# A change to a kernel

A Trainium2 kernel in Tile. Each change is traced through the code before it is run; then its result is given, and at the end why.

## The inputs

From the reference program:

~~~python
D_MODEL = 1024
BATCH = 1
SEQ = 1024
DEPTH = 1
DEC_BATCH = 8
DEC_SEQ = 1
PAST_LEN = 8192
PAGE_SIZE = 128
RET_HEADS = 4
RET_DK = 128
RET_DV = 256
RET_QK = RET_HEADS * RET_DK
RET_V = RET_HEADS * RET_DV
GDN_HEADS = 8
GDN_DK = 128
GDN_DV = 128
GDN_QK = GDN_HEADS * GDN_DK
GDN_V = GDN_HEADS * GDN_DV
CONV_W = 4
CONV_CH = 2 * GDN_QK + GDN_V
CHUNK = 64
N_MEM = 256
X_HEADS = 4
X_HD = D_MODEL // X_HEADS
D_FF = ((8 * D_MODEL + 3 * 256 - 1) // (3 * 256)) * 256
ROPE_BASE = 10000.0
EPS = 1e-6
IN_SIZES = (RET_QK, RET_QK, RET_V, RET_V, CONV_CH, GDN_V, GDN_HEADS, GDN_HEADS, D_MODEL, D_MODEL)
D_IN = RET_QK * 2 + RET_V * 2 + CONV_CH + GDN_V + 2 * GDN_HEADS + 2 * D_MODEL
kernel_name = 'hybrid_retention_gdn_memxattn_step'
_first_inputs = setup_inputs
~~~

The reference program's inputs, by name, type and shape:

~~~text
x_prompt: float32 [1, 1024, 1024]
x_sample: float32 [8, 1, 1024]
state_ret: float32 [1, 8, 4, 128, 256]
state_gdn: float32 [1, 8, 8, 128, 128]
state_conv: float32 [1, 8, 3, 3072]
cache_mem_k: float32 [1, 8, 256, 4, 256]
cache_mem_v: float32 [1, 8, 256, 4, 256]
mem_prompt: float32 [1, 256, 1024]
norm_mix_g: float32 [1, 1024]
w_in: float32 [1, 1024, 9232]
ret_gn_g: float32 [1, 1024]
w_branch_a: float32 [1, 1024, 1024]
gdn_conv_w: float32 [1, 4, 3072]
gdn_a_log: float32 [1, 8]
gdn_dt_bias: float32 [1, 8]
gdn_norm_g: float32 [1, 128]
w_branch_b: float32 [1, 1024, 1024]
w_out: float32 [1, 1024, 1024]
norm_x_g: float32 [1, 1024]
mem_norm_g: float32 [1, 1024]
w_xq: float32 [1, 1024, 1024]
w_xk: float32 [1, 1024, 1024]
w_xv: float32 [1, 1024, 1024]
w_xo: float32 [1, 1024, 1024]
norm_ffn_g: float32 [1, 1024]
w_gate: float32 [1, 1024, 2816]
w_up: float32 [1, 1024, 2816]
w_down: float32 [1, 2816, 1024]
norm_final_g: float32 [1024]
~~~

## The kernel

This version passes the check below. Parts that the changes do not touch are left out, as marked.

~~~python
import math
from contextlib import ExitStack
import numpy as np
import concourse.bass as bass
import concourse.tile as tile
from concourse import mybir
F32 = mybir.dt.float32
F32R = mybir.dt.float32r
AF = mybir.ActivationFunctionType
ALU = mybir.AluOpType
AX = mybir.AxisListType
PSUM = bass.MemoryType.PSUM
DRAM = bass.MemoryType.DRAM
P = 128
T = 1024
NS = 8
NT = T + NS
D = 1024
KT = D // P
BLK = NT // 3
BLOCKS = [(0, BLK), (BLK, 2 * BLK), (2 * BLK, NT)]
NFF = 22
H = NT // 2
HALVES = [(0, H // 2), (H // 2, H)]
NK = NFF // 2
EPS = 1e-6
RH, RV = 4, 256
GH = 8
NCH = T // P
# ... lines 30 to 63 left out
def layout(i):
# ... lines 65 to 67 left out
    cst, rot, _, _ = constants()
# ... lines 69 to 87 left out
    w_down = a["w_down"][0].reshape(NFF // 2, 2, P, D).swapaxes(0, 1).reshape(NFF * P, D)
# ... lines 89 to 118 left out
def build(tc, io):
    nc = tc.nc
    ve, se, ge = nc.vector, nc.scalar, nc.gpsimd
# ... lines 122 to 131 left out
    _, _, GAM, GAMC = constants()
    dma = nc.sync.dma_start
    with ExitStack() as es:
        def pool(name, bufs=1, space=None, side=None, stack=es):
# ... lines 136 to 144 left out
        wp = pool("wp", 2)
        ev = pool("ev", 2)
        r1s = ExitStack()
        r1p = pool("r1p", 16, side="right", stack=r1s)
# ... lines 149 to 184 left out
        def r1tile(name, dt=F32R):
            return r1p.tile([P, NT], dt, name=name, tag="r1")
        def split(hi, lo, src, scale=None):
            if scale is None:
                se.activation(hi, src, AF.Copy)
                return ve.tensor_tensor(lo, src, hi.bitcast(F32), op=ALU.subtract)
            else:
                se.activation(hi, src, AF.Copy, scale=scale)
                ve.scalar_tensor_tensor(lo, src, scale, hi.bitcast(F32), op0=ALU.mult, op1=ALU.subtract)
# ... lines 194 to 201 left out
            return stage[-1].tile([P, KT, P], F32, name="wf", tag="wf", bufs=1)
        def wsplit(src, kt=KT, m=P):
            wf = staging()[:, :kt, :m]
            wl, wh = (wp.tile([P, KT, P], F32R, name=n, tag=n) for n in ("wl", "wh"))
            dma(out=wf, in_=src)
            se.activation(wh[:, :kt, :m], wf, AF.Copy)
            if wlo[0] is ge:
                pieces(4, wl[:, :kt, :m], wf, wh[:, :kt, :m].bitcast(F32), ALU.subtract)
            else:
                ve.tensor_tensor(wl[:, :kt, :m], wf, wh[:, :kt, :m].bitcast(F32), op=ALU.subtract)
# ... lines 212 to 234 left out
        def mm3(out, wh, wl, xh, xl, cols, kt, m=P, along=True):
# ... lines 236 to 242 left out
        def dense(src, xh, xl, evac, kt=KT, m=P, blocks=BLOCKS, ps=pd):
            wh, wl = wsplit(src, kt, m)
            for a, b in blocks:
                pt = ps()
                last = mm3(pt[:m, :b - a], wh, wl, xh, xl, slice(a, b), kt, m, ps is pd)
# ... lines 248 to 261 left out
        xh = [r1tile(f"x0h{k}") for k in range(KT)]
        xl = [r1tile(f"x0l{k}") for k in range(KT)]
# ... lines 264 to 288 left out
        def side_evac(tl, dst, silu=False, tanh=False, keep=None):
            def f(pt, a, b):
                n = b - a
                e = ev.tile([P, BLK], F32, name=f"ev{tl}", tag="ev")
                ve.tensor_tensor(e[:, :n], pt, rsB[:, a:b], op=ALU.mult)
                if silu:
                    th = ev.tile([P, BLK], F32, name=f"eth{tl}", tag="eth", bufs=1)
# ... lines 296 to 308 left out
        W = T + 4 * NS
        def gtile(tag, name, bufs=1, w=512):
# ... lines 311 to 314 left out
        def load_x(k):
            t = gtile("k", f"xs{k}", 2, NT) if k % 2 else ga.tile([P, W + 3], F32, name=f"xs{k}", tag="pre", bufs=2)
# ... lines 317 to 336 left out
        for k in range(KT):
            for a, b in [(0, NT)] if k else BLOCKS:
                split(xh[k][:, a:b], xl[k][:, a:b], xs[k][:, a:b], gains[:, G_MIX, k:k + 1])
            s = ga.tile([P, W], F32, name=f"xsq{k}", tag="cy")[:, :NT] if k % 2 else gtile("v", f"xsq{k}", 1, NT) if k else sq
# ... lines 341 to 351 left out
        for pt, f, m in zip(pts, (fa, fs), (16, P)):
            for p, (a, b) in zip(pt, BLOCKS):
                f(p[:m, :b - a], a, b)
        pt = pi("pab")
# ... lines 356 to 367 left out
        se.activation(tb, bbv, AF.Exp, scale=-1.0)
        ve.tensor_scalar(tb, tb, 1.0, None, op0=ALU.add)
# ... lines 370 to 372 left out
        se.activation(gg, gg, AF.Exp, scale=-1.0)
        se.activation(ea, adt[:, 0:8], AF.Exp)
        se.activation(gg, gg, AF.Ln, bias=c_one)
        ve.scalar_tensor_tensor(gg, u1, 0.0, gg, op0=ALU.max, op1=ALU.add)
        ve.scalar_tensor_tensor(gg, gg, -1.0, ea.unsqueeze(1).to_broadcast([P, 9, 8]), op0=ALU.mult, op1=ALU.mult)
        gt = small(GH, NCH)
        ve.tensor_copy(gt, gg[:, :8, :].rearrange("p c h -> p h c"))
# ... lines 380 to 382 left out
        gt2 = gt.rearrange("p h c -> p (h c)")
        pt = pi("pg")
# ... lines 385 to 390 left out
        ve.tensor_tensor(fl(ekh), gl, fl(gcum), op=ALU.subtract)
# ... lines 392 to 395 left out
        pt = pi("pgr")
# ... lines 397 to 414 left out
        ve.tensor_scalar(gg5, gg5, 0.5, None, op0=ALU.mult)
        qs, ks, vs, zs = (lp.tile([P, GH, NS], F32, name=n) for n in ("qs", "ks", "vs", "zs"))
        def conv_in(tl, name):
            pre = ga.tile([P, W + 3], F32, name=f"pre{name}", tag="pre", bufs=2)
# ... lines 419 to 431 left out
        def conv_silu(tl, pre, dst, name):
            ch = tl - T_GQ
            cy = ga.tile([P, W], F32, name=f"cy{name}", tag="cy", bufs=1)
            se.activation(cy, pre[:, 0:W], AF.Copy, scale=cw[:, ch, 0:1])
            for i in range(1, 4):
                ve.scalar_tensor_tensor(cy, pre[:, i:i + W], cw[:, ch, i:i + 1], cy, op0=ALU.mult, op1=ALU.add)
# ... lines 438 to 507 left out
        def gdn_back(h):
# ... lines 509 to 518 left out
            S = None
            for u in range(2):
                S, o = yield from gdn_chain(h, u, (*units[u][:2], *kv[u + 1], k, nb, Us[u]), S)
                late.setdefault(h, []).append(o)
            dma(out=io["o_sgdn"][h], in_=S)
            done.add(f"chain {h}")
        def gdn_decay(h, u):
            n = f"{h}_{u}"
            hc = slice(4 * u, 4 * u + 4)
# ... lines 528 to 531 left out
            pieces(2, v4(A), v4(qe), bcol(gcum[:, h, hc]), ALU.subtract)
# ... lines 533 to 537 left out
        def gdn_kk(h, u, k, A, sc8):
            n = f"{h}_{u}"
            hc = slice(4 * u, 4 * u + 4)
# ... lines 541 to 551 left out
            for c in range(4):
                s = slice(c * P, (c + 1) * P)
# ... lines 554 to 581 left out
        def gdn_solve32(h, As):
            scr = dr.tile([NCH, 4, 32, 32], F32, name=f"scr{h}")
            for u in range(2):
                for b in range(4):
                    s = slice(32 * b, 32 * b + 32)
# ... lines 587 to 602 left out
            U = gp.tile([P, NCH, 32], F32, name=f"U32{h}", tag="U32")
            dma(out=U, in_=xsc.rearrange("c p i -> p c i"))
            return U
        def gdn_inverses(h, units, U32):
            cc = lambda t, c: t[:, c * P:(c + 1) * P]
            sh = [P, 4, 4, 32]
            As, Us = [t[2] for t in units], [gtile("U", f"U{h}_{u}", 2) for u in range(2)]
# ... lines 610 to 617 left out
            for lv in range(2):
# ... lines 619 to 632 left out
                for u in range(2):
# ... lines 634 to 636 left out
                    ve.tensor_tensor(odd(Us[u])[:r], odd(Us[u])[:r], pt[:r, :256].rearrange("p (c g i) -> p c g i", c=4, g=2 - lv), op=ALU.subtract)
# ... lines 638 to 641 left out
        def gdn_chain(h, u, unit, S):
            qe, qk, kh, bv, k, nb, U = unit
            pot = po("pot")
            for c in range(4):
                s = slice(c * P, (c + 1) * P)
                R = bv[:, s]
                if S is not None:
                    pv = pst("pkS")[:, :P]
                    te.matmul(pv, lhsT=k[:, u * 512 + c * P:u * 512 + (c + 1) * P], rhs=S, start=True, stop=True)
# ... lines 651 to 654 left out
                te.matmul(pv, lhsT=U[:, s], rhs=R, start=True, stop=True)
                vn = gp.tile([P, P], F32, name=f"vn{h}_{u}_{c}", tag="vn", bufs=2)
                se.activation(vn, pv, AF.Copy)
                if S is not None:
                    te.matmul(pot[:, s], lhsT=S, rhs=qe[:, s], start=True, stop=False)
# ... lines 660 to 662 left out
                te.matmul(pot[:, s], lhsT=vn, rhs=qk[:, s], start=S is None, stop=True)
                Sn = gp.tile([P, P], F32, name=f"S{h}_{u}_{c}", tag="S", bufs=2)
                if S is None:
                    ve.tensor_copy(Sn, pS)
                else:
                    ve.scalar_tensor_tensor(Sn, S, egl[:, h, 4 * u + c:4 * u + c + 1], pS, op0=ALU.mult, op1=ALU.add)
                S = Sn
# ... lines 670 to 674 left out
            return S, oT
        def gdn_outs(h):
# ... lines 677 to 680 left out
            for u in n:
# ... lines 682 to 684 left out
                pieces(2, lo[u], rs[u], hi[u].bitcast(F32), ALU.subtract)
# ... lines 686 to 702 left out
        with tc.manual_schedule(engines={mybir.EngineType.PE}):
            for h in range(GH):
# ... lines 705 to 708 left out
                for i, n in enumerate("kqv"):
# ... lines 710 to 715 left out
                    elif n == "q":
                        side(T_RG + h, rgd[:, h], silu=True, keep=rgs[:, h])
                side(T_Z + h, zd[h], silu=True, keep=zs[:, h])
# ... lines 719 to 739 left out
        e1 = pool("e1", 2)
# ... lines 741 to 749 left out
        def rtile(tag, name, w, bufs=1):
            return rp.tile([P, w], F32, name=name, tag=tag, bufs=bufs)
        def group_norm(pl, o, n, mv, name):
            st6 = pl.tile([P, NCH, 6], F32, name=f"st{name}", tag="st6", bufs=2)
# ... lines 754 to 760 left out
        def swapped(w, t, r):
            for o, i in ((slice(0, 64), slice(64, P)), (slice(64, P), slice(0, 64))):
# ... lines 763 to 766 left out
        ve.tensor_tensor(qks, qkr4, rots[0], op=ALU.mult)
        ve.tensor_tensor(qks, qks, qkw, op=ALU.add)
        qrs, krs = qks[:, 0], qks[:, 1]
        def ret_qk(h, u):
            n = f"{h}_{u}"
            cs = slice(u * 512, u * 512 + 512)
# ... lines 773 to 787 left out
        def halves(tag, name, shape, bufs=1):
            return [rp.tile(shape, F32R, name=f"{name}{t}", tag=f"{tag}{t}", bufs=bufs) for t in "hl"]
        def ret_pre(h, u, qk, v):
# ... lines 791 to 801 left out
            ge.tensor_tensor(qs_[1], q, qs_[0].bitcast(F32), op=ALU.subtract)
# ... lines 803 to 809 left out
            ge.tensor_tensor(scs[1], sc_, scs[0].bitcast(F32), op=ALU.subtract)
# ... lines 811 to 820 left out
        def ret_state(h, u, pre, S):
# ... lines 822 to 824 left out
            S, Sp = S
            ot = rp.tile([P, 4, RV], F32, name=f"ot{n}", tag="ot")
            for c in (0, 2):
# ... lines 828 to 832 left out
                for i in range(2):
                    Sn = rtile("rS", f"rS{n}_{c + i}", RV, 2)
                    if S is None:
                        ve.tensor_copy(Sn, pS[:, i])
                    else:
                        ve.scalar_tensor_tensor(Sn, S, GAMC[h], pS[:, i], op0=ALU.mult, op1=ALU.add)
                    S = Sn
                    if u + c + i < 4:
                        Sps.append(halves("rS", f"rS{n}_{c + i}", [P, RV], 2))
                        split(*Sps[-1], S)
# ... lines 843 to 854 left out
            for c in range(4):
                ve.tensor_scalar(ot[:, c], ot[:, c], mv[:, c, 0:1], mv[:, c, 1:2], op0=ALU.subtract, op1=ALU.mult)
            return (S, Sp), ot
        def ret_out(h, u, ot):
            n = f"{h}_{u}"
            cs = slice(u * 512, u * 512 + 512)
# ... lines 861 to 885 left out
        def ret_states():
            for i, (h, u) in enumerate(units):
# ... lines 888 to 890 left out
                S, outs[i] = yield from ret_state(h, u, pre.pop(i), S if u else (None, None))
                if u:
                    dma(out=io["o_sret"][h], in_=S[0])
# ... lines 894 to 903 left out
        def stile(tag, name, shape, bufs=1):
# ... lines 905 to 909 left out
        ve.tensor_scalar(ksc, krs, SCL, None, op0=ALU.mult)
        dots = stile("dots", "dots", [NS, GH + RH])
        prod = e1.tile([P, BLK], F32, name="prod", tag="gt")[:, :(GH + RH) * NS].rearrange("p (h b) -> p h b", b=NS)
# ... lines 913 to 981 left out
        def gdn_sample(h, r):
# ... lines 983 to 997 left out
            ve.scalar_tensor_tensor(vn, pg[:NS], egs[:, h:h + 1], vr, op0=ALU.mult, op1=ALU.subtract)
# ... lines 999 to 1055 left out
        def ret_samples_out():
# ... lines 1057 to 1061 left out
            ve.tensor_tensor(oTr, oTr, both(mur), op=ALU.subtract)
# ... lines 1063 to 1080 left out
        sqa = e1.tile([P, BLK], F32, name="sqa", tag="gt")[:, :NMEM]
        def memory_in():
            yield "gdn samples"
            for k0 in (0, 4):
# ... lines 1085 to 1087 left out
                for k in range(k0, k0 + 4):
                    g = gains[:, G_MEM, k:k + 1]
                    ge.tensor_scalar(mhl[k], t[:, k - k0], g, None, op0=ALU.mult)
                    ve.scalar_tensor_tensor(mll[k], t[:, k - k0], g, mhl[k].bitcast(F32), op0=ALU.mult, op1=ALU.subtract)
# ... lines 1092 to 1099 left out
        def kv(m, w, val, ps=pd):
            def f(pt, a, b):
                e = ev.tile([P, BLK], F32, name=f"kv{m}", tag="ev")[:, :NMEM]
                ve.tensor_tensor(e, pt, rsm, op=ALU.mult)
                dma(out=io["o_vT" if val else "o_kT"][:, m], in_=e)
                if val:
# ... lines 1106 to 1108 left out
                    v2 = ev.tile([P, BLK], F32, name=f"ve{m}", tag="eth", bufs=1)[:, :NMEM].rearrange("p (j d) -> p j d", j=2)
# ... lines 1110 to 1112 left out
        def branch_b(m):
            def f(pt, a, b):
                n = b - a
                g = e1.tile([P, BLK], F32, name=f"tb{m}", tag="gt")
                dma(out=g[:, :n], in_=tbd[m][:, a:b])
                e = ev.tile([P, BLK], F32, name=f"mb{m}", tag="ev")
# ... lines 1119 to 1121 left out
        with tc.manual_schedule(engines={mybir.EngineType.PE}):
# ... lines 1123 to 1139 left out
            for k in range(KT):
# ... lines 1141 to 1145 left out
                hi, lo = split_in(bd[k], sb[:, 1, k], f"b{k}", r1tile, stile("si0", f"bf{k}", [P, T], 2))
# ... lines 1147 to 1179 left out
        def branch_a(m):
            gh[m], gl_[m] = r1tile(f"mgh{m}"), r1tile(f"mgl{m}")
            def f(pt, a, b):
                n = b - a
                g = e1.tile([P, BLK], F32, name=f"ta{m}", tag="gt")
                dma(out=g[:, :n], in_=tad[m][:, a:b])
                y = e2.tile([P, BLK], F32, name=f"my{m}", tag="my")
                dma(out=y[:, :n], in_=mbd[m][:, a:b])
                e = ev.tile([P, BLK], F32, name=f"ma{m}", tag="ev")
# ... lines 1189 to 1200 left out
        def residual(w, ih, il, old, new_d, gi, new, sq, name):
            oh, ol = [None] * KT, [None] * KT
            def one(m):
                oh[m], ol[m] = new(m)(f"{name}h{m}"), new(m)(f"{name}l{m}")
                def f(pt, a, b):
                    n = b - a
                    y = e2.tile([P, BLK], F32, name=f"xr{m}", tag="my")
                    dma(out=y[:, :n], in_=old(m)[:, a:b])
                    e = ev.tile([P, BLK], F32, name=f"xn{m}", tag="ev")
# ... lines 1210 to 1212 left out
                    q2 = e1.tile([P, BLK], F32, name=f"xq{m}", tag="gt")
# ... lines 1214 to 1229 left out
        def memory_split(name, src, lo):
            f, hi = r1tile(f"{name}f", F32)[:, :T], r1tile(f"{name}h")[:, :T]
# ... lines 1232 to 1238 left out
        def xtile(tag, name, shape, bufs=1):
# ... lines 1240 to 1250 left out
        def attn(h, q, tb):
            ph, pl = (xp.tile([P, 2, 512], F32R, name=f"P{n}{h}_{tb}", tag=f"P{n}", bufs=1) for n in "hl")
            prs = []
            for t2 in range(2):
                pt = pi("psc")
                for j in range(2):
                    c = slice(tb * 512 + t2 * 256 + j * P, tb * 512 + t2 * 256 + (j + 1) * P)
                    for d in range(2):
                        kk = 2 * h + d
                        n = slice((kk % 4) * NMEM, (kk % 4 + 1) * NMEM)
                        three(pt[:, j * NMEM:(j + 1) * NMEM], q[d][0][:, c], q[d][1][:, c], *(t[:, n] for t in mem[f"k{kk // 4}"]), d == 0, d == 1)
                prs.append(softmax(pt.rearrange("p (j n) -> p j n", j=2), P, 2, f"{h}_{tb}_{t2}"))
            for m in range(2):
# ... lines 1264 to 1266 left out
                split(ph[:, m], pl[:, m], pt)
            for d in range(2):
                pt = pi("ppv")
                for m in range(2):
                    n = slice(h * 256 + d * P, h * 256 + (d + 1) * P)
                    three(pt, *(t[:, n] for t in mem[f"v{m}"]), ph[:, m], pl[:, m], m == 0, m == 1)
                c = slice(tb * 512, tb * 512 + 512)
# ... lines 1274 to 1309 left out
        for h in range(4):
            q = [(r1tile(f"qh{2 * h + d}"), r1tile(f"ql{2 * h + d}"), xtile("qs", f"qs{2 * h + d}", [P, NS], 4)) for d in range(2)]
            for d in range(2):
                def f(pt, a, b, q=q[d]):
                    n = min(b, T) - a
                    e = ev.tile([P, BLK], F32, name=f"eq{2 * h + d}", tag="ev")[:, :b - a]
# ... lines 1316 to 1322 left out
            new = r1tile if h < 2 else r2tile
# ... lines 1324 to 1333 left out
        xrd = [[dr.tile([P, 4, H], F32, name=f"x2d{r}{c}") for c in range(2)] for r in range(2)]
        half = lambda c: slice(c * H, (c + 1) * H)
        halves_of = lambda c: [(c * H + a, c * H + b) for a, b in HALVES]
# ... lines 1337 to 1341 left out
        def residual_half(c, ms):
            for m in ms:
                r, j = divmod(m, 4)
                if j % 2 == 0:
                    xr[r][c][j // 2] = pair(r1tile, f"xr{r}{c}{j}", F32)
                def f(pt, a, b, m=m, r=r, j=j):
                    n = b - a
                    y = e2.tile([P, BLK], F32, name=f"xs{m}", tag="my")
                    dma(out=y[:, :n], in_=x1d[m][:, a:b])
                    e = quarter(r, c, j)[:, a - c * H:b - c * H]
                    with tc.high_priority():
                        taken[0] = ve.tensor_tensor(e, pt, y[:, :n], op=ALU.add)
                    dma(out=xrd[r][c][:, j, a - c * H:b - c * H], in_=e)
                    q2 = e1.tile([P, BLK], F32, name=f"xq{m}", tag="gt")
                    se.activation(sqx[:, a:b] if m == 0 else q2[:, :n], e, AF.Square)
                    if m:
                        ge.tensor_tensor(sqx[:, a:b], sqx[:, a:b], q2[:, :n], op=ALU.add)
                    se.activation(e, e, AF.Copy, scale=gains[:, G_FFN, m:m + 1])
                taken[1] = dense(io["w_xo"][m], oh, ol, f, blocks=[(c * H + a, c * H + b) for a, b in HALVES])
        def scale(r, c):
            for i in range(2):
                e = xr[r][c][i]
                ve.tensor_tensor(e, e, rsB[:, half(c)].unsqueeze(1).to_broadcast([P, 2, H]), op=ALU.mult)
        xo = {}
        def operands(p, new, srcs):
            xo[p] = []
            for j, s in enumerate(srcs):
                t = pair(new, f"xo{p}_{j}")
                split(t[:, 0], t[:, 1], s)
                xo[p].append(t)
        quarters = lambda r, c: [quarter(r, c, j) for j in range(4)]
        residual_half(0, range(KT))
        rsnorm(rsB, sqx, D, halves_of(0))
        residual_half(1, range(3))
        with tc.issue_after(taken[0].ins):
            scale(0, 0)
        operands(1, r2tile, quarters(0, 0))
        scale(1, 0)
        operands(2, r2tile, quarters(1, 0))
        residual_half(1, range(3, KT))
        xt3 = [pair(r1tile, f"xt3{i}", F32) for i in range(2)]
        for i in range(2):
            ve.tensor_tensor(xt3[i], xr[1][1][i], xr[0][1][i], op=ALU.subtract)
        ast.close()
        pss.close()
        pds.close()
        psf = pool("psf", 2, PSUM, stack=xst)
        def banks(tag, name):
            return [psf.tile([P, 512], F32, name=f"{name}{i}", tag=tag)[:, :H // 2] for i in range(2)]
        fp = pool("fp", 1, stack=xst)
        def ftile(tag, name, shape, bufs=1, dt=F32):
            return fp.tile(shape, dt, name=name, tag=tag, bufs=bufs)
        stage[:] = [fp, fp, fp, wp]
        nop = [0]
        def wop(name):
            nop[0] += 1
            tag = ("wl", "wh", "wo")[nop[0] % 3]
            t = (ftile(tag, name, [P, KT, P], 2, F32R) if tag == "wo" else wp.tile([P, KT, P], F32R, name=name, tag=tag))
            return t[:, :4], t[:, 4:]
        def wraw(name):
            stage.append(stage.pop(0))
            return stage[-1].tile([P, KT, P], F32, name=name, tag="wf", bufs=1 if stage[-1] is wp else 3)
        def three(out, w, x, s, start, stop):
            te.matmul(out, lhsT=w[0], rhs=x[:, 0, s], start=start, stop=False, skip_group_check=True)
            te.matmul(out, lhsT=w[0], rhs=x[:, 1, s], start=False, stop=False, skip_group_check=True)
            return te.matmul(out, lhsT=w[1], rhs=x[:, 0, s], start=False, stop=stop, skip_group_check=True)
        BANK = {1: "a", 2: "a", 6: "b", 7: "c", 4: "c", 5: "d", 3: "d"}
        BANK1 = {**BANK, 1: "b", 2: "b", 7: "a", 4: "a"}
        hd1 = [dr.tile([P, 1, H], F32, name=f"hda{j}") for j in range(NK)]
        hd2, hd3, hd4 = ([dr.tile([P, 2, H], F32, name=f"hd{n}{j}") for j in range(NK)] for n in "bcd")
        HD = {1: (hd1, 0), 2: (hd2, 0), 3: (hd2, 1), 5: (hd3, 0), 6: (hd3, 1), 7: (hd4, 0), 4: (hd4, 1)}
        wsd = [dr.tile([P, 4, NK, P], F32, name=f"wsd{m}") for m in range(4)]
        WSD = {3: 0, 7: 1, 5: 2, 6: 3}
        hid = [None, None]
        stores = []
        def flush(behind):
            with tc.issue_after(behind.ins):
                for out, in_ in stores:
                    dma(out=out, in_=in_)
            del stores[:]
        def down_weights(m, a, b):
            n = b - a
            t = ftile("sd", f"sd{m}_{a}", [P, 5, 2, P], 2)
            a11, a12, a21, a22, s2 = (t[:, i, :n] for i in range(5))
            for i in range(2):
                dma(out=t[:, 2 * i:2 * i + 2, :n], in_=io["w_down"][m + 4 * i].rearrange("p (e k) c -> p e k c", e=2)[:, :, a:b])
            ge.tensor_tensor(a22, a21, a22, op=ALU.add)
            ge.tensor_tensor(s2, a22, a11, op=ALU.subtract)
            ge.tensor_tensor(a21, a11, a21, op=ALU.subtract)
            ge.tensor_tensor(a12, a12, s2, op=ALU.subtract)
            stores.append((wsd[m][:, :, a:b], t[:, 1:5, :n]))
        chunks = [(m, a, min(a + 2, NK)) for m in range(4) for a in range(0, NK, 2)]
# ... lines 1434 to 1465 stand in the diff
                if p in (4, 7) and first:
                    if self.ft == 1:
                        t = e2.tile([P, NT], F32, name="V1", tag="sqx", bufs=1)
                        self.V = [t[:, a:b] for a, b in HALVES]
                    else:
                        self.V = [e2.tile([P, BLK], F32, name=f"V{self.ft}_{i}", tag="my")[:, :H // 2] for i in range(2)]
                if p == 4:
                    self.W = ftile("W", f"W{self.ft}", [P, H])
                for i, (a, e) in enumerate(HALVES):
                    for k in range(4):
                        last = three(self.at[tag][i], (w[0][:, k], w[1][:, k]), xo[p][k], slice(a, e), first and k == 0, k == 3)
                    self.after(p, i, self.at[tag][i], slice(a, e))
                self.seen.append(p)
                return last
            def after(self, p, i, pt, s):
                t, U = self.t, self.U[i]
                s2 = slice(H + s.start, H + s.stop)
                if p == 1:
                    se.activation(U, pt, AF.Copy)
                elif p == 6:
                    ve.tensor_tensor(U, pt, U, op=ALU.add)
                    if 7 in self.seen:
                        ve.tensor_tensor(self.V[i], self.V[i], U, op=ALU.add)
                elif p == 7 and 6 not in self.seen:
                    se.activation(self.V[i], pt, AF.Copy)
                elif p == 7:
                    ve.tensor_tensor(self.V[i], pt, U, op=ALU.add)
                elif p == 2:
                    self.silu = se.activation(t[:, s], pt, AF.Silu)
                elif p == 5:
                    ve.tensor_tensor(self.V[i], pt, self.V[i], op=ALU.add)
                elif p == 4:
                    ve.tensor_tensor(self.W[:, s], pt, U, op=ALU.add)
                    ve.tensor_tensor(t[:, s], self.W[:, s], t[:, s], op=ALU.mult)
                else:
                    ve.tensor_tensor(t[:, s2], pt, U, op=ALU.add)
                    self.silu = se.activation(t[:, s2], t[:, s2], AF.Silu)
                    ve.tensor_tensor(t[:, s2], t[:, s2], self.V[i], op=ALU.mult)
            def rest(self, order):
                for p in order:
                    self.product(p)
                self.done()
            def done(self):
                hid[self.ft % 2], jj = self.t, self.ft // 2
                if self.ft % 2 == 0:
                    stores.append((hd1[jj], self.t[:, half(0)].unsqueeze(1)))
                else:
                    (b11, b12), (b21, b22) = ([x[:, half(c)] for c in range(2)] for x in hid)
                    stores.append((hd2[jj], self.t.rearrange("p (i t) -> p i t", i=2)))
                    ta, tb = (pair(r1tile, f"t{n}{jj}", F32) for n in "ab")
                    for o, x, y in ((ta[:, 0], b12, b11), (ta[:, 1], b22, ta[:, 0]), (tb[:, 0], b22, b12), (tb[:, 1], b21, ta[:, 1])):
                        ge.tensor_tensor(o, x, y, op=ALU.subtract)
                    stores.append((hd3[jj], ta))
                    stores.append((hd4[jj], tb))
                if self.ft > 1 and chunks:
                    for _ in range(2 if len(chunks) > NFF - 1 - self.ft else 1):
                        down_weights(*chunks.pop(0))
        f0 = Pair(0)
        last = f0.product(1)
        with tc.issue_after(last.ins):
            norm = rsnorm(rsB, sqx, D, halves_of(1), lambda name: psf.tile([P, 512], F32, name=name, tag="d"))
        with tc.issue_after(norm.ins):
            f0.product(2)
# ... lines 1529 to 1538 stand in the diff
            for i in range(2):
                x, y = (xr[r][c][i], xr[0][0][i]) if p == 5 else (xr[1][1][i], xr[0][1][i]) if p == 6 else (xr[1][0][i], xr[0][1][i])
                ve.tensor_tensor(xr[r][c][i], x, y, op=ALU.subtract)
            operands(p, new, quarters(r, c))
            if p == 5:
                scale(1, 1)
            for f in fs:
                f.product(p)
        operands(3, r1tile, quarters(1, 1))
        for f, p in ((f0, 3), (f1, 5), (f1, 3)):
# ... lines 1549 to 1555 stand in the diff
        for out, in_ in stores:
            dma(out=out, in_=in_)
        with tc.issue_after(t.silu.ins):
            se.preload_act_table_set("natural_log_exp_and_others")
        sqx = e2.tile([P, NT], F32, name="sqx3", tag="sqx", bufs=1)
        rsB = cp.tile([P, NT], F32, name="rsB3", tag="rsB")
        acc = [[[None, None] for _ in range(2)] for _ in range(2)]
        Us = [pair(r1tile, f"Us{i}", F32) for i in range(2)]
        POOL = 4, 5, 6
        def slot(k, name, dt=F32R):
            return (r1tile if k < 3 else r2tile)(name, dt)
        def total(r, c, m, s):
            x = acc[r][c][m // 2][:, m % 2, s]
            g = slice(c * H + s.start, c * H + s.stop)
            q2 = e1.tile([P, BLK], F32, name=f"fq{m}", tag="gt")[:, :H // 2]
            first = m == 0 and r == c
            se.activation(sqx[:, g] if first else q2, x, AF.Square)
            if not first:
                ge.tensor_tensor(sqx[:, g], sqx[:, g], q2, op=ALU.add)
            k = 4 * r + m
            if k in POOL:
                se.activation(x, x, AF.Copy, scale=gains[:, G_FIN, k:k + 1])
        def down_evac(p, m, i, pt, s):
            def q(r, c):
                return acc[r][c][m // 2][:, m % 2, s]
            u = Us[m // 2][:, m % 2, s]
            if p == 1:
                se.activation(u, pt, AF.Copy)
            elif p in (6, 7):
                ve.tensor_tensor(u, pt, u, op=ALU.add)
                for o in [q(0, 1)] if p == 6 else [q(1, 0), q(1, 1)]:
                    ge.tensor_tensor(o, o, u, op=ALU.add)
            for r, c in {1: [(0, 0)], 2: [(0, 0)], 4: [(1, 0)], 5: [(1, 1), (0, 1)], 3: [(0, 1)]}.get(p, []):
                ve.tensor_tensor(q(r, c), pt, q(r, c), op=ALU.add)
            for pp, r, c in ((2, 0, 0), (4, 1, 0), (5, 1, 1), (3, 0, 1)):
                if p == pp:
                    total(r, c, m, s)
        def finish(c, s):
            a, b = c * H + s.start, c * H + s.stop
            pt = psf.tile([P, 512], F32, name="pn", tag="d")[:, :b - a]
            te.matmul(pt, lhsT=ones, rhs=sqx[:, a:b], start=True, stop=True)
            se.activation(rsB[:, a:b], pt, AF.Ln, scale=1.0 / D, bias=c_eps)
            se.activation(rsB[:, a:b], rsB[:, a:b], AF.Exp, scale=-0.5)
            for k in range(KT):
                x = acc[k // 4][c][k % 4 // 2][:, k % 2, s]
                if k in POOL:
                    ge.tensor_tensor(x, x, rsB[:, a:b], op=ALU.mult)
                else:
                    ve.scalar_tensor_tensor(x, x, gains[:, G_FIN, k:k + 1], rsB[:, a:b], op0=ALU.mult, op1=ALU.mult)
                dma(out=io["yT"][:, k, a:b], in_=x)
        nr = [0]
        def down_operand(p):
            out = []
            src, i = HD[p]
            for k in range(NK):
                nr[0] += 1
                tag, bufs = (("S1", 2), ("S2", 2), ("W", 1), ("sd", 2), ("sd", 2))[nr[0] % 5]
                raw = ftile(tag, f"hr{p}_{k}", [P, H], bufs)
                dma(out=raw, in_=src[k][:, i])
                t = pair(lambda n, dt: slot(k, n, dt), f"ho{p}_{k}")
                split(t[:, 0], t[:, 1], raw)
                out.append(t)
            return out
        def down_weight(p, m, a, b):
            if p in WSD:
                return wsd[m][:, WSD[p], a:b]
            k0 = NK if p in (2, 4) else 0
            return io["w_down"][m + (4 if p == 4 else 0)][:, k0 + a:k0 + b]
        def down_pieces(p, m):
            for a in range(0, NK, 8):
                b = min(a + 8, NK)
                raw = wraw(f"wd{p}_{m}_{a}")
                dma(out=raw[:, :b - a], in_=down_weight(p, m, a, b))
                for a2 in range(a, b, 4):
                    b2 = min(a2 + 4, b)
                    h, l = wop(f"wd{p}_{m}_{a2}")
                    split(h[:, :b2 - a2], l[:, :b2 - a2], raw[:, a2 - a:b2 - a])
                    yield a2, b2, h, l
        tags = "abcd"
        for p in (1, 2, 6, 7, 4, 5):
            x = down_operand(p)
            if p == 1:
                for c in range(2):
                    for r in range(2):
                        for i in range(2):
                            acc[r][c][i] = pair(r1tile, f"acc{r}{c}{i}", F32)
                            dma(out=acc[r][c][i], in_=xrd[r][c][:, 2 * i:2 * i + 2])
            for m in range(4):
                pts = banks(tags[m], f"D{p}_{m}_")
                for a, b, h, l in down_pieces(p, m):
                    for i, (s, e) in enumerate(HALVES):
                        for k in range(a, b):
                            three(pts[i], (h[:, k - a], l[:, k - a]), x[k], slice(s, e), k == 0, k == NK - 1)
                for i, (s, e) in enumerate(HALVES):
                    down_evac(p, m, i, pts[i], slice(s, e))
                if p == 5 and m == 1:
                    for s, e in HALVES:
                        finish(0, slice(s, e))
        x = down_operand(3)
        for i, (s, e) in enumerate(HALVES):
            for m in range(4):
                pt = banks(tags[m], f"E{i}_{m}_")[0]
                for a, b, h, l in down_pieces(3, m):
                    for k in range(a, b):
                        three(pt, (h[:, k - a], l[:, k - a]), x[k], slice(s, e), k == 0, k == NK - 1)
                down_evac(3, m, i, pt, slice(s, e))
            finish(1, slice(s, e))
# ... lines 1663 to 1676 left out
~~~

## The check

Each version is built for the chip and then run in the instruction-level simulator with its race detector on. The run must end, and the outputs must be finite and agree with the reference within bounds. A version can fail by a data race, a semaphore race, a deadlock, NaN or inf, wrong values, a read of memory that it has not written, or a refusal by the build. The simulator fills memory that was never written with NaN and refuses most reads of bytes that still belong to an earlier tile. Tile gives a tile its slot at its first write; tiles of one tag take their slots in the order in which the code first writes them, while other ready work may be reordered; a deadlock over slots is found when the kernel is built.

## Change 1, to the kernel above

~~~diff
--- before.py
+++ after.py
@@ -1434,32 +1434,41 @@
         class Pair:
             def __init__(self, ft):
                 self.ft = ft
-                wg, wu = wraw(f"wg{ft}"), wraw(f"wu{ft}")
+                if ft == 2:
+                    wg, wu = (ftile("sd", f"w{n}{ft}", [P, 5, 2, P], 2).rearrange("p a b c -> p (a b) c")[:, :KT] for n in "gu")
+                else:
+                    wg, wu = wraw(f"wg{ft}"), wraw(f"wu{ft}")
                 dma(out=wg, in_=io["w_gate"][ft])
                 flush(dma(out=wu, in_=io["w_up"][ft]))
                 a11, a12, a21, a22 = wg[:, :4], wg[:, 4:], wu[:, :4], wu[:, 4:]
-                s1, s2 = (ftile(f"S{i}", f"S{i}_{ft}", [P, 4, P], 2) for i in (1, 2))
-                self.srcs = {1: a11, 2: a12, 3: s2, 4: a22, 5: s1, 6: s2, 7: a21}
-                self.sums = {5: (s1, a21, a22, ALU.add), 6: (s2, s1, a11, ALU.subtract), 7: (a21, a11, a21, ALU.subtract),
-                             3: (s2, a12, s2, ALU.subtract)}
+                self.raw = a11, a12, a21, a22
+                self.srcs = {1: a11, 2: a12, 4: a22, 7: a21}
                 self.at, self.seen = {}, []
+                if ft != 2:
+                    self.prepare()
                 if ft < 2:
                     self.sum(5, 6, 7)
                 self.t = r1tile(f"hid{ft}", F32)
-                up = ev if ft % 2 else e1
-                self.U = [up.tile([P, BLK], F32, name=f"U{ft}_{i}", tag="ev" if ft % 2 else "gt")[:, :H // 2] for i in range(2)]
+                self.U = [self.t[:, H + a:H + b] for a, b in HALVES]
+            def prepare(self):
+                a11, a12, a21, a22 = self.raw
+                s1, s2 = (ftile(f"S{i}", f"S{i}_{self.ft}", [P, 4, P], 2) for i in (1, 2))
+                self.srcs.update({3: s2, 5: s1, 6: s2})
+                self.sums = {5: (s1, a21, a22, ALU.add), 6: (s2, s1, a11, ALU.subtract), 7: (a21, a11, a21, ALU.subtract),
+                             3: (s2, a12, s2, ALU.subtract)}
             def sum(self, *qs):
                 for q in qs:
                     if q in self.sums:
                         o, x, y, op = self.sums.pop(q)
                         (ve if self.ft < 2 and q == 3 else ge).tensor_tensor(o, x, y, op=op)
             def weights(self, p):
-                self.sum(*{6: (5, 6), 7: (5, 7), 5: (5,), 3: (5, 6, 3)}.get(p, ()))
+                if p not in (1, 2):
+                    self.sum(*{6: (5, 6), 7: (5, 7), 5: (5,), 3: (5, 6, 3)}.get(p, ()))
                 w = wop(f"w{p}_{self.ft}")
                 split(*w, self.srcs[p])
                 return w
             def product(self, p):
-                w, tag = self.weights(p), (BANK1 if self.ft == 1 else BANK)[p]
+                w, tag = self.weights(p), "c" if self.ft == 2 and p < 3 else (BANK1 if self.ft == 1 else BANK)[p]
                 first = {2: 1, 4: 7, 7: 4, 5: 3, 3: 5}.get(p) not in self.seen
                 if first:
                     self.at[tag] = banks(tag, f"P{p}_")
@@ -1529,10 +1538,13 @@
         f1 = Pair(1)
         for p in (1, 2):
             f1.product(p)
+        f2 = Pair(2)
+        for p in (1, 2):
+            f2.product(p)
         for x in xt3:
             ve.tensor_tensor(x, x, rsB[:, half(1)].unsqueeze(1).to_broadcast([P, 2, H]), op=ALU.mult)
         operands(7, r2tile, [xt3[j // 2][:, j % 2] for j in range(4)])
-        for f in (f0, f1):
+        for f in (f1, f0):
             f.product(7)
         scale(0, 1)
         for p, new, (r, c), fs in ((5, r2tile, (0, 1), [f0]), (6, r1tile, (0, 1), [f0, f1]), (4, r1tile, (1, 0), [f0, f1])):
@@ -1549,7 +1561,9 @@
             f.product(p)
         f0.done()
         f1.done()
-        for ft in range(2, NFF):
+        f2.prepare()
+        f2.rest((6, 7, 5, 4, 3))
+        for ft in range(3, NFF):
             t = Pair(ft)
             t.rest((1, 6, 7, 2, 5, 4, 3))
         assert not chunks
~~~

### Trace

**Step 1. The hunks in order.**
- `Pair.__init__`: for `ft == 2` the raw weights `wg`, `wu` come from tag "sd" of `fp` (2 bufs) instead of `wraw`.
- The sums `s1`, `s2` (tags "S1", "S2") move to a new `prepare`, which Pair 2 does not call at once.
- `self.U` is no longer two tiles of tag "ev"/"gt". It is `self.t[:, H + a:H + b]`, part of the Pair's r1 tile.
- `weights` skips `sum` for p in (1, 2).
- `product` gives Pair 2 the bank tag "c" for p = 1 and 2.
- The main sequence builds `f2 = Pair(2)` and runs products 1 and 2 after those of `f1`. Product 7 now goes to `f1` before `f0`.
- After `f1.done()` come `f2.prepare()` and `f2.rest((6, 7, 5, 4, 3))`, and the loop starts at 3.

**Step 2. The "sd" weights.** Does the shape fit? [P, 5, 2, P] rearranged to [P, 10, P] and cut to `[:, :KT]` is [P, 8, P], which is what `wg[:, :4]` and `wg[:, 4:]` need. The DMAs `dma(out=wg, ...)` and `dma(out=wu, ...)` write all eight columns before `split(*w, self.srcs[p])` reads a11 or a12. Both "sd" slots are then held until the last reads by f2's sums and splits. The next "sd" tile is in `down_weights`, called from f2's `done()` at `if self.ft > 1 and chunks`, after product 3. Its first write waits only for work placed before it. This closes.

**Step 3. `prepare` and the sums.** Does anything read `self.sums` or `srcs[3, 5, 6]` before they exist? Pair 2 runs products 1 and 2 only; `if p not in (1, 2)` skips `sum`, and srcs holds 1, 2, 4 and 7. `f2.prepare()` then precedes `f2.rest`. In it, 6 does sums 5 and 6, 7 does sum 7 (a21 = a11 − a21), 5 and 4 need nothing new, and 3 does s2 = a12 − s2. Product 6's split reads s2 before that. The names and order are right.

**Step 4. U inside t.** Could U be overwritten while needed? p = 1 writes U, which is t[:, H+a:H+b]. p = 2 and 4 write `t[:, s]`, the lower half. p = 6 updates U in place, 7 or 4 reads it. p = 3 writes `t[:, s2]` with s2 = H + s, exactly U's bytes, by `tensor_tensor(t[:, s2], pt, U)`, elementwise onto the same addresses. In every order used (f0: 1, 2, 7, 5, 6, 4, 3; f1: 1, 2, 7, 6, 4, 5, 3; f2: 1, 2, 6, 7, 5, 4, 3; later Pairs: 1, 6, 7, 2, 5, 4, 3) p = 3 is last. One PSUM input plus one SBUF input is legal for VectorE. Values hold. The first write of a hid tile does move from p = 2 to p = 1.

**Step 5. Banks.** f2's p = 1 makes `banks("c", ...)`, two tiles. p = 2 has 1 in `seen`, so it accumulates into the same `at["c"]`, as f0 does in "a". The copy into U between them reads a partial sum, which the Trainium skill's PSUM page allows when synchronised. Then f1's 7 goes to "a" and f0's 7 to new "c" tiles, whose slots free after f2's Silu. f2's own 7 later makes new "c" tiles because 4 is not seen, and 4 accumulates there. This closes.

**Step 6. The r1 slots up to operand 3.** `r1p = pool("r1p", 16, ...)` with the single tag "r1". Count with f2's tile, whose first write is now early.
- After the three Pairs' product 1: xr 8, xt3 2, hid0, hid1, hid2 = 13.
- Operand 7 and operand 5 go to r2; xt3 is freed, and xr[0][0] after p = 5's subtraction. Left: xr 6 + hid 3 = 9.
- Operand 6 (`r1tile`): 4 tiles, 13. The p = 4 subtraction then frees xr[0][1]: 11. Operand 4: 15; xr[1][0] is then freed: 13.
- Operand 3: its tiles j = 0 and 1 bring 15, xr[1][1][0] is then freed (14), and j = 2 and 3 bring 16. It just fits; xr[1][1][1] then goes, leaving 15: twelve operand tiles and three hid tiles.

**Step 7. The r1 slots at `f1.done()`.** Fifteen slots are held. Are there two more for ta and tb? `ta, tb = (pair(r1tile, f"t{n}{jj}", F32) for n in "ab")`. The writes run (ta[:, 0], b12, b11), (ta[:, 1], b22, ta[:, 0]), (tb[:, 0], b22, b12), (tb[:, 1], b21, ta[:, 1]).
- ta's first write takes slot 16.
- tb's first write, b22 − b12, needs a seventeenth. It reads hid1 (b22) and hid0 (b12) itself, so neither can be released before it.
- ta is read after it, by tb[:, 1].
- The twelve tiles of `xo[6]`, `xo[4]` and `xo[3]` are read by every later Pair up to `ft = 21`.
- hid2 is held: f2's later products write it, and its last readers are its stores and Pair 3's `done()`, where `hid` pairs it with hid3.

**Step 8. Can anything relieve the count?** Could hid2 be taken later than ta and tb? No: `f2.product(1)` writes U, inside hid2, and stands in the code before `f1.done()`; one tag's first writes keep code order. Could hid2 be finished before tb? Its release needs f3's `done()`, which writes ta1 and tb1 of the same tag after tb of `f1.done()`. So tb waits for hid2's release, which waits behind tb. Before the change hid2's tile was first written after `f1.done()`, and the count was 12 + hid0 + hid1 + ta + tb = 16, exactly full. `pair`'s body is left out, but a [P, 2, H] F32 pair is one NT-wide r1 tile, and that baseline total agrees with the pool.

**Step 9. The remaining places.** Swapping f1 and f0 for product 7 only changes which bank tag is claimed first. f1's V is the "sqx" tile, f0's and f2's are "my" tiles, and f2's come after f0's product 3 has read V. Later Pairs of the loop count 12 + 2 + 2 = 16, as before. No second fault shows.

**Step 10. Weighing.** Arithmetic, operands and banks hold up. The single fault is the r1 pool: seventeen tiles must be live at once in sixteen slots, with no releasable one among them, on every schedule that keeps the tag's order. The forecast is a slot deadlock found when the kernel is built, at tb's first write in `f1.done()`.

Verdict before the run: it deadlocks (chance of passing: 4 in 100).

### Result

The version deadlocked.

~~~text
DeadlockException: Deadlock detected!
Tile wu6_20757 (needed by I-20759, InstDMACopy from kernel.py::1442) is waiting for a slot of tag 'wf' of pool 'wp' (bufs=1); all of that tag's slots are held by wu4_20253.
Tile tb0_19809 (needed by I-19812, InstTensorTensor from kernel.py::1526) is waiting for a slot of tag 'r1' of pool 'r1p' (bufs=16); all of that tag's slots are held by hid0_19207, hid1_19285, hid2_19350, ta0_19808, xo3_0_19697, xo3_1_19700, xo3_2_19703, xo3_3_19706, xo4_0_19621, xo4_1_19624, xo4_2_19627, xo4_3_19630, xo6_0_19541, xo6_1_19544, xo6_2_19547, xo6_3_19550.
Tile w7_4_20329 (needed by I-20330, InstActivation from kernel.py::189) is waiting for a slot of tag 'wh' of pool 'wp' (bufs=2); all of that tag's slots are held by w2_3_20106, w3_3_20199.
Tile w5_4_20391 (needed by I-20392, InstActivation from kernel.py::189) is waiting for a slot of tag 'wl' of pool 'wp' (bufs=2); all of that tag's slots are held by w4_3_20166, w6_4_20297.
Tile P1_0_20267 (needed by I-20269, InstMatmult from kernel.py::128) is waiting for a slot of tag 'a' of pool 'psf' (bufs=2); all of that tag's slots are held by P1_0_20011, P1_1_20012.
Tile P6_0_20300 (needed by I-20302, InstMatmult from kernel.py::128) is waiting for a slot of tag 'b' of pool 'psf' (bufs=2); all of that tag's slots are held by P6_0_20044, P6_1_20045.
Tile w3_4_20455 (needed by I-20456, InstActivation from kernel.py::189) is waiting for a slot of tag 'wo' of pool 'fp' (bufs=2); all of that tag's slots are held by w1_4_20264, w2_4_20362.
Tile wg7_21006 (needed by I-21008, InstDMACopy from kernel.py::1441) is waiting for a slot of tag 'wf' of pool 'fp' (bufs=3); all of that tag's slots are held by wg5_20502, wg6_20756, wu5_20503.
Tile sd1_4_20992 (needed by I-20993, InstDMACopy from kernel.py::1427) is waiting for a slot of tag 'sd' of pool 'fp' (bufs=2); all of that tag's slots are held by sd1_0_20742, sd1_2_20749.
[cut]
~~~

## Trying a fix

Step 7 found this fault: tb0, whose first write is at kernel.py::1526, needs the seventeenth of 16 r1 slots. The printed holders are hid0, hid1, hid2, ta0 and the twelve of xo3, xo4 and xo6. The cut message's other waits are for later work. One tile must live elsewhere.

~~~diff
--- before.py
+++ after.py
@@ -1522,5 +1522,9 @@
                     (b11, b12), (b21, b22) = ([x[:, half(c)] for c in range(2)] for x in hid)
                     stores.append((hd2[jj], self.t.rearrange("p (i t) -> p i t", i=2)))
-                    ta, tb = (pair(r1tile, f"t{n}{jj}", F32) for n in "ab")
+                    ta = pair(r1tile, f"ta{jj}", F32)
+                    if jj:
+                        tb = pair(r1tile, f"tb{jj}", F32)
+                    else:
+                        tb = e2.tile([P, NT], F32, name="tb0", tag="sqx", bufs=1).rearrange("p (i t) -> p i t", i=2)
                     for o, x, y in ((ta[:, 0], b12, b11), (ta[:, 1], b22, ta[:, 0]), (tb[:, 0], b22, b12), (tb[:, 1], b21, ta[:, 1])):
                         ge.tensor_tensor(o, x, y, op=ALU.subtract)
~~~

At f1.done() r1 then holds 12 operand tiles, three hid tiles and ta0: 16. tb0 takes the one "sqx" slot, free after V1's last read in f1's product 3 and not wanted again before sqx3. No space is added. Pair(3) flushes the stores that free hid0, hid1 and ta0 for hid3. Later pairs count 16. The remaining risk is a fault hidden behind the deadlock, such as a slot cycle around f2's "sd" or bank tiles; none shows. Chance of passing: 85 in 100.

The patched version passed the check.

The run confirms that `tb0` in tag "sqx" of `e2` lifts the deadlock and that the check passes; the patched version was not run on a chip. The patch cures the fault for the check and keeps f2's early products. It takes the one slot of "sqx", which V1 held. tb0 must wait for V1's last read, but that read is in the write of b22, which tb0's first write waits for in any case. Holding f2's early results outside r1, in "gt" and "ev", would be another place.

## Why change 1 failed

The deciding rule is that a tile gets its slot at its first write, and that one tag's first writes keep the order of the code. The section on the check states it. Before the change, U stood in tiles of "gt" and "ev", and the loop built Pair 2 only after `f1.done()`, so no third hid tile was live when the pool was exactly full.

On a chip. The build stops while the instructions are being ordered, so no program exists and nothing reaches a chip.

The trace in hindsight. The forecast was right, and steps 7 and 8 decided it: the holders they name are those in the message, and tb is the waiter. The patched version leaves hid2 early and passes with tb outside the tag, which bears out the count.

A phrase of step 9 is false: that swapping the two Pairs "only changes which bank tag is claimed first". `wop` also rotates its tag with each product: the seventh call, now f1's 7, takes "wh" and the eighth, f0's 7, takes "wo"; unswapped, they would trade. This did no harm to the verdict.

Step 7's and step 8's reading of `pair`, whose body is left out, is settled by the message: each operand tile and ta0 holds one slot.

To carry over. When a change starts one stage of a software pipeline earlier and so writes a tile of a shared tag sooner, recount that tag's live tiles at each later first write before the early tile's release.
